# A change to a kernel

A Trainium2 kernel in Tile for eight cores. Each change is traced through the code before it is run; then its result is given, and at the end why.

## The inputs

From the reference program:

~~~python
D_MODEL = 1024
BATCH = 1
SEQ = 1024
DEPTH = 1
GLA_HEADS = 4
GLA_DK = 64
GLA_DV = 128
GLA_GATE_RANK = 16
GLA_GATE_TEMP = 16.0
GLA_CHUNK = 64
SWA_HEADS = 8
SWA_KV_HEADS = 2
SWA_HEAD_DIM = 64
SWA_WINDOW = 128
SWA_BLOCK = 128
PEER_HEADS = 8
PEER_N_KEYS = 128
PEER_N_EXPERTS = PEER_N_KEYS * PEER_N_KEYS
PEER_QUERY_DIM = 256
PEER_TOPK = 16
PEER_TOKEN_BLOCK = 128
RMS_EPS = 1e-6
GLA_QK_WIDTH = GLA_HEADS * GLA_DK
GLA_WIDTH = GLA_HEADS * GLA_DV
SWA_WIDTH = SWA_HEADS * SWA_HEAD_DIM
SWA_KV_WIDTH = SWA_KV_HEADS * SWA_HEAD_DIM
MIX_WIDTH = GLA_WIDTH + SWA_WIDTH
IN_WIDTH = 2 * GLA_QK_WIDTH + GLA_WIDTH + GLA_GATE_RANK + GLA_WIDTH + SWA_WIDTH + 2 * SWA_KV_WIDTH
kernel_name = "hymba_gla_swa_peer_adaln"
_drawn_inputs = setup_float32
def setup_float32(seed: int = 0) -> dict:
    key = jax.random.key(0)
    ks = jax.random.split(key, 24)
    f32 = jnp.float32
    n = lambda k, shape, sc: (jax.random.normal(k, shape, f32) * sc)
    gain = lambda k, shape: 1.0 + 0.02 * jax.random.normal(k, shape, f32)
    half = PEER_QUERY_DIM // 2
    return {
        "x": n(ks[0], (BATCH, SEQ, D_MODEL), 1.0),
        "c": n(ks[1], (BATCH, D_MODEL), 1.0),
        "w_ada": n(ks[2], (DEPTH, D_MODEL, 6 * D_MODEL), 0.5 * D_MODEL ** -0.5),
        "b_ada": n(ks[3], (DEPTH, 6 * D_MODEL), 0.02),
        "norm1_g": gain(ks[4], (DEPTH, D_MODEL)),
        "norm2_g": gain(ks[5], (DEPTH, D_MODEL)),
        "w_in": n(ks[6], (DEPTH, D_MODEL, IN_WIDTH), D_MODEL ** -0.5),
        "w_gla_alpha": n(ks[7], (DEPTH, GLA_GATE_RANK, GLA_QK_WIDTH), GLA_GATE_RANK ** -0.5),
        "b_gla_alpha": n(ks[8], (DEPTH, GLA_QK_WIDTH), 0.1),
        "gla_norm_g": gain(ks[9], (DEPTH, GLA_WIDTH)),
        "swa_sinks": n(ks[10], (DEPTH, SWA_HEADS), 0.5),
        "swa_norm_g": gain(ks[11], (DEPTH, SWA_WIDTH)),
        "w_out": n(ks[12], (DEPTH, MIX_WIDTH, D_MODEL), MIX_WIDTH ** -0.5),
        "w_peer_q": n(ks[13], (DEPTH, D_MODEL, PEER_HEADS * PEER_QUERY_DIM), D_MODEL ** -0.5),
        "peer_keys_1": n(ks[14], (DEPTH, PEER_N_KEYS, half), half ** -0.5),
        "peer_keys_2": n(ks[15], (DEPTH, PEER_N_KEYS, half), half ** -0.5),
        "peer_u": n(ks[16], (DEPTH, PEER_N_EXPERTS, D_MODEL), D_MODEL ** -0.5),
        "peer_v": n(ks[17], (DEPTH, PEER_N_EXPERTS, D_MODEL), 0.2),
        "final_g": gain(ks[18], (D_MODEL,)),
    }
def setup_float32(seed=0):
    import zlib
    import numpy as np
    out = dict(_drawn_inputs(seed))
    spreads = {}
    factors = {'norm1_g': 7.195,
     'norm2_g': 64.0,
     'b_gla_alpha': 8.0,
     'gla_norm_g': 22.964,
     'swa_sinks': 200.0,
     'swa_norm_g': 64.0,
     'final_g': 26.028}
    for name, (base, spread) in spreads.items():
        noise = np.random.default_rng([zlib.crc32(name.encode()), seed]).standard_normal(out[name].shape)
        drawn = base * np.exp(spread * noise) if base else spread * noise
        out[name] = __import__('jax').numpy.asarray(drawn.astype(out[name].dtype))
    for name, factor in factors.items():
        out[name] = (out[name] * factor).astype(out[name].dtype)
    return out
def setup_inputs():
    return {k: jnp.asarray(v).astype(jnp.bfloat16) for k, v in setup_float32(0).items()}
~~~

## The kernel

This version passes the check below. Parts that the changes do not touch are left out, as marked.

~~~python
import numpy as np
import concourse.bass as bass
from concourse import mybir
BF = mybir.dt.bfloat16
F32 = mybir.dt.float32
I32 = mybir.dt.int32
AF = mybir.ActivationFunctionType
OP = mybir.AluOpType
AX = mybir.AxisListType
CORES = ("core_a", "core_b", "hbm")
GROUPS = [list(range(8))]
P = 128
NEG = -3.0e38
def input_shard_spec():
    return {
        "w_ada": (None, None, CORES),
        "b_ada": (None, CORES),
        "peer_u": (None, CORES, None),
        "peer_v": (None, CORES, None),
    }
def _cand_pairs():
    return [(i, j) for i in range(16) for j in range(16) if (i + 1) * (j + 1) <= 16]
def kernel(tc, ins, outs):
    nc = tc.nc
    out = outs[0]
    A = {k: v for k, v in ins.items()}
    q = np.arange(128)[:, None]
    kk = np.arange(256)[None, :]
    dist = q + 128 - kk
    valid = (dist >= 0) & (dist < 128)
    slopes = 2.0 ** (-(np.arange(8) + 1.0))
    base = np.where(valid[:, None, :], -slopes[None, :, None] * dist[:, None, :], -1e30)
    base0 = base.copy()
    base0[:, :, :128] = -1e30
    swa_np = np.stack([base0] + [base] * 7).astype(np.float32)
    swa_tab = nc.inline_tensor(swa_np.reshape(8 * 128, 2048), name="swa_bias_tab")
    pm_tab = nc.inline_tensor(np.tril(np.ones((8, 8)), -1).astype(np.float32), name="prefix_tab")
    causal_np = (np.arange(128)[:, None] <= np.arange(128)[None, :]).astype(np.float32)
    causal_tab = nc.inline_tensor(causal_np, name="causal_tab")
    ident_tab = nc.inline_tensor(np.eye(128, dtype=np.float32), name="ident_tab")
    pairs = _cand_pairs()
    NCAND = len(pairs)
# ... lines 43 to 45 left out
    es = ExitStack()
    with es:
        const = es.enter_context(tc.sbuf_pool(name="const", bufs=1))
        ps = es.enter_context(tc.psum_pool(name="ps", bufs=1))
        utp = es.enter_context(tc.sbuf_pool(name="utp", bufs=1))
        slots = es.enter_context(tc.sbuf_pool(name="slots", bufs=1, side="right"))
        def mm_tile(name="mm"):
            return ps.tile([P, 512], F32, name=name, tag="mm", bufs=4)
        def tp_tile(name="tp"):
            return ps.tile([P, 1024], BF, name=name, tag="tp", bufs=2)
        def acc_tile(name="acc"):
            return ps.tile([P, 512], F32, name=name, tag="acc", bufs=2)
        def xchg(dst, src, repeat=None, rearrange=None):
            with tc.collective(replica_groups=GROUPS, shared_outs=[dst], sems=1) as cc:
                (recv,) = cc.sems
                inc = cc.remote_dma_broadcast_einops(dst, src, remote_sem=recv, repeat=repeat, rearrange=rearrange)
                cc.wait_inc(recv, inc, acquire=[dst])
        pid = nc.sync.partition_id()
        identf = const.tile([P, P], F32, name="identf")
        nc.scalar.dma_start(out=identf[:], in_=ident_tab[:, :])
        identb = const.tile([P, P], BF, name="identb")
        nc.vector.tensor_copy(identb[:], identf[:])
        onesb = const.tile([P, P], BF, name="onesb")
        nc.vector.memset(onesb[:], 1.0)
        eps = const.tile([P, 1], F32, name="eps")
        nc.vector.memset(eps[:], 1e-6)
        cols = const.tile([P, 40], F32, name="cols")
        modc = const.tile([P, 48], F32, name="modc")
        gs1 = const.tile([P, 8], F32, name="gs1")
        gs2 = const.tile([P, 8], F32, name="gs2")
        x1T = const.tile([P, 8, P], F32, name="x1T")
        h2T = const.tile([P, 8, P], BF, name="h2T")
        UT = utp.tile([P, 8, 2048], BF, name="UT", tag="ut")
        def rs_exp(dst, src, tmp, scale):
            nc.scalar.activation(tmp, src, AF.Ln, bias=eps[:, 0:1], scale=scale)
            nc.scalar.activation(dst, tmp, AF.Exp, scale=-0.5)
        fr = tc.sbuf_pool(name="front", bufs=1)
        front = fr.__enter__()
        xn = front.tile([P, 2, 1024], BF, name="xn")
        xf = A["x"][0]
        nc.sync.dma_start(out=xn[:, 0, :], in_=xf[bass.ds(((pid + 7) % 8) * 128, 128), :])
        nc.sync.dma_start(out=xn[:, 1, :], in_=xf[bass.ds(pid * 128, 128), :])
        rows = front.tile([40, P], BF, name="rows")
        for r0, nr, name in ((0, 8, "c"), (8, 8, "norm1_g"), (16, 8, "norm2_g"), (24, 4, "gla_norm_g"),
                             (28, 4, "swa_norm_g"), (32, 2, "b_gla_alpha"), (34, 6, "b_ada")):
            nc.scalar.dma_start(out=rows[r0:r0 + nr, :], in_=A[name][0].rearrange("(r p) -> r p", p=P))
        wada = slots.tile([P, 8, 768], BF, name="wada", tag="ws")
        wsrc = A["w_ada"][0].rearrange("(k p) n -> p k n", p=P)
        nc.sync.dma_start(out=wada[:, 0:4, :], in_=wsrc[:, 0:4, :])
        nc.sync.dma_start(out=wada[:, 4:8, :], in_=wsrc[:, 4:8, :])
        win = slots.tile([P, 8, 2320], BF, name="win", tag="big")
        isrc = A["w_in"][0].rearrange("(k p) n -> p k n", p=P)
        walpha = front.tile([16, 256], BF, name="walpha")
        nc.scalar.dma_start(out=walpha[:], in_=A["w_gla_alpha"][0])
        for a, b in ((0, 512), (512, 1040), (1552, 2320), (1040, 1552)):
            nc.sync.dma_start(out=win[:, :, a:b], in_=isrc[:, :, a:b])
        bias_s = front.tile([P, 8, 256], F32, name="bias_s")
        nc.sync.dma_start(out=bias_s[:].rearrange("p h k -> p (h k)"), in_=swa_tab[bass.ds(pid * 128, 128), :])
        causal = front.tile([P, P], F32, name="causal")
        nc.scalar.dma_start(out=causal[:], in_=causal_tab[:, :])
        pmask = front.tile([P, 8], F32, name="pmask")
        nc.sync.dma_start(out=pmask[:], in_=pm_tab[bass.ds(pid, 1), :].squeeze(0).partition_broadcast(P))
        sinkb = front.tile([P, 8], BF, name="sinkb")
        nc.scalar.dma_start(out=sinkb[:], in_=A["swa_sinks"][0].partition_broadcast(P))
        cps = tp_tile("cps")
        nc.tensor.transpose(cps[:, 0:40], rows[:, :], identb[0:40, 0:40])
        nc.vector.tensor_copy(cols[:], cps[:, 0:40])
        ccol = cols[:, 0:8]
        sc1 = front.tile([P, 8], F32, name="sc1")
# ... lines 115 to 119 left out
        ck = front.tile([P, 8, 2], BF, name="ck")
# ... lines 121 to 127 left out
        modm = front.tile([P, 6], F32, name="modm")
# ... lines 129 to 131 left out
        modall = front.tile([P, 8, 6], F32, name="modall")
        xchg(modall[:], modm[:], repeat="R p f -> S p R f")
        nc.vector.tensor_copy(modc[:], modall[:].rearrange("p r f -> p (r f)"))
        shift1, scale1, gate1 = modc[:, 0:8], modc[:, 8:16], modc[:, 16:24]
        shift2, scale2, gate2 = modc[:, 24:32], modc[:, 32:40], modc[:, 40:48]
        nc.vector.scalar_tensor_tensor(gs1[:], scale1, 1.0, cols[:, 8:16], OP.add, OP.mult)
        nc.vector.scalar_tensor_tensor(gs2[:], scale2, 1.0, cols[:, 16:24], OP.add, OP.mult)
        xT = front.tile([P, 8, 256], BF, name="xT")
        sq = front.tile([P, 8, 256], BF, name="sq")
# ... lines 141 to 150 left out
        rsb = front.tile([P, 256], F32, name="rsb")
        rst = front.tile([P, 256], F32, name="rst")
        rs_exp(rsb[:], ssq[:, 0:256], rst[:], 1.0 / 1024)
        hT = front.tile([P, 8, 2, 256], BF, name="hT")
        for k in range(8):
            xr = front.tile([P, 256], F32, name="xr", tag="xr", bufs=4)
# ... lines 157 to 160 left out
        OWN = slice(128, 256)
        def projT(dst, lhs, tok):
            n = 0
            for k in range(8):
                for s in range(2):
                    nc.tensor.matmul(dst, lhs(k), hT[:, k, s, tok], start=(n == 0), stop=(n == 15))
                    n += 1
        def proj(dst, a, b, tok):
            n = 0
            for k in range(8):
                for s in range(2):
                    nc.tensor.matmul(dst, hT[:, k, s, tok], win[:, k, a:b], start=(n == 0), stop=(n == 15))
                    n += 1
# ... lines 174 to 179 left out
        aT = front.tile([16, P], F32, name="aT")
        nc.vector.tensor_copy(aT[:], pA[0:16, 0:128])
        walf = front.tile([16, 256], F32, name="walf")
# ... lines 183 to 186 left out
        kT = front.tile([P, 2, P], F32, name="kT")
        nc.vector.tensor_copy(kT[:].rearrange("p a b -> p (a b)"), pK[:, 0:256])
        qT = front.tile([P, 2, P], F32, name="qT")
        nc.scalar.activation(qT[:].rearrange("p a b -> p (a b)"), pK[:, 256:512], AF.Copy, scale=0.125)
        za = front.tile([P, 2, P], F32, name="za")
        zm = front.tile([P, 2, P], F32, name="zm")
# ... lines 193 to 199 left out
        cs = front.tile([P, 2, P], F32, name="cs")
        onesf = front.tile([P, P], F32, name="onesf")
# ... lines 202 to 206 left out
        vg = front.tile([P, 512], F32, name="vg")
        nc.scalar.copy(vg[:], pV[:])
        pay = front.tile([P, 260], F32, name="pay")
        nc.vector.tensor_copy(pay[:, 256:258], cs[:, :, 127])
        nc.vector.memset(pay[:, 258:260], 0.0)
        last = front.tile([P, 2], F32, name="last")
        nc.vector.tensor_scalar(last[:], cs[:, :, 127], 1.0 / 16, None, OP.mult)
        kh = front.tile([P, 2, P], F32, name="kh")
# ... lines 215 to 220 left out
        khT = front.tile([P, 256], F32, name="khT")
# ... lines 222 to 227 left out
        allst = front.tile([P, 8, 260], F32, name="allst")
        xchg(allst[:], pay[:], repeat="R p f -> S p R f")
        qsp = front.tile([P, 8, P], F32, name="qsp")
        nc.gpsimd.memset(qsp[:], 0.0)
        pQ = mm_tile("pQ")
        for j in range(4):
# ... lines 234 to 242 left out
        ksT = front.tile([P, 256], F32, name="ksT")
# ... lines 244 to 247 left out
        vs = front.tile([P, 256], BF, name="vs")
# ... lines 249 to 251 left out
        rg = front.tile([P, 512], F32, name="rg")
        sil = front.tile([P, 512], F32, name="sil")
        nc.vector.tensor_copy(rg[:], pR[:])
        nc.vector.tensor_scalar(sil[:], rg[:], -1.0, 80.0, OP.mult, OP.min)
        nc.scalar.activation(sil[:], sil[:], AF.Exp)
        nc.vector.tensor_scalar(sil[:], sil[:], 1.0, None, OP.add)
        nc.vector.reciprocal(sil[:], sil[:])
        nc.gpsimd.tensor_mul(sil[:], sil[:], rg[:])
        sink = front.tile([P, 8], F32, name="sink")
        nc.vector.tensor_copy(sink[:], sinkb[:])
        scs = bias_s
        mx = front.tile([P, 8], F32, name="mx")
        for hp in range(4):
            pSc = mm_tile("pSc")
            for u in range(2):
                h = 2 * hp + u
                nc.tensor.matmul(pSc[:, 256 * u:256 * u + 256], qsp[:, h, :], ksT[:], start=True, stop=True)
            nc.vector.tensor_tensor(scs[:, 2 * hp:2 * hp + 2, :].rearrange("p a b -> p (a b)"), pSc[:],
                                    bias_s[:, 2 * hp:2 * hp + 2, :].rearrange("p a b -> p (a b)"), OP.add)
            nc.vector.tensor_reduce(mx[:, 2 * hp:2 * hp + 2], scs[:, 2 * hp:2 * hp + 2, :], AX.X, OP.max)
        nc.vector.tensor_tensor(mx[:], mx[:], sink[:], OP.max)
        nmx = front.tile([P, 8], F32, name="nmx")
        nc.vector.tensor_scalar(nmx[:], mx[:], -1.0, None, OP.mult)
        esink = front.tile([P, 8], F32, name="esink")
        nc.vector.tensor_add(esink[:], sink[:], nmx[:])
        nc.scalar.activation(esink[:], esink[:], AF.Exp)
        pexp = front.tile([P, 8, 256], BF, name="pexp")
        den = front.tile([P, 8], F32, name="den")
# ... lines 280 to 283 left out
        pT = front.tile([P, 16, P], BF, name="pT")
# ... lines 285 to 296 left out
        osw = front.tile([P, 8, 64], F32, name="osw")
        nc.vector.tensor_tensor(osw[:], pO[:].rearrange("p (h d) -> p h d", d=64),
                                den[:].unsqueeze(2).to_broadcast([P, 8, 64]), OP.mult)
        junk = front.tile([P, 512], F32, name="junk")
        sss = front.tile([P, 1], F32, name="sss")
        nc.scalar.activation(junk[:], osw[:].rearrange("p a b -> p (a b)"), AF.Square, accum_out=sss[:])
        rss = front.tile([P, 1], F32, name="rss")
        rs_exp(rss[:], sss[:], sss[:], 1.0 / 512)
        mixo = front.tile([P, 1024], BF, name="mixo")
        nc.vector.tensor_scalar(mixo[:, 512:1024], osw[:].rearrange("p a b -> p (a b)"), rss[:, 0:1], None, OP.mult)
        mid = cs[:].rearrange("p a (i t) -> p a i t", t=32)[:, :, :, 15]
        qi = front.tile([P, 2, 4, 32], F32, name="qi")
# ... lines 309 to 312 left out
        qpad = front.tile([P, 2, 2, P], F32, name="qpad")
        qbp = front.tile([P, 2, 2, P], F32, name="qbp")
        nc.gpsimd.memset(qpad[:], 0.0)
        nc.gpsimd.memset(qbp[:], 0.0)
        qe = front.tile([P, 2, P], F32, name="qe")
# ... lines 318 to 322 left out
        ki = front.tile([P, 2, 4, P], F32, name="ki")
# ... lines 324 to 333 left out
        at = front.tile([P, 4, P], F32, name="at")
        nc.vector.tensor_tensor(at[:], pAt[:].rearrange("p (h t) -> p h t", t=P),
                                causal[:].unsqueeze(1).to_broadcast([P, 4, P]), OP.mult)
        bm = front.tile([P, 2, 8], F32, name="bm")
        nc.vector.tensor_tensor(bm[:], allst[:, :, 256:258].rearrange("p r a -> p a r"),
                                pmask[:].unsqueeze(1).to_broadcast([P, 2, 8]), OP.mult)
        pr = front.tile([P, 2, 8], F32, name="pr")
        for p in range(2):
            nc.vector.tensor_tensor_scan(pr[:, p, :], onesf[:, 0:8], bm[:, p, :], 0.0, OP.mult, OP.add)
        wst = front.tile([P, 2, 8], F32, name="wst")
# ... lines 344 to 346 left out
        state = front.tile([P, 2, P], F32, name="state")
        for p in range(2):
            nc.vector.tensor_scalar(state[:, p, :], allst[:, 0, 128 * p:128 * p + 128], wst[:, p, 0:1], None, OP.mult)
            for r in range(1, 7):
                nc.vector.scalar_tensor_tensor(state[:, p, :], allst[:, r, 128 * p:128 * p + 128], wst[:, p, r:r + 1],
                                               state[:, p, :], OP.mult, OP.add)
        pG = acc_tile("pG")
        for h in range(4):
# ... lines 355 to 357 left out
        ssg = front.tile([P, 4], F32, name="ssg")
        rsg = front.tile([P, 4], F32, name="rsg")
# ... lines 360 to 362 left out
        for h in range(4):
            nc.vector.scalar_tensor_tensor(mixo[:, 128 * h:128 * h + 128], pG[:, 128 * h:128 * h + 128], rsg[:, h:h + 1],
                                           sil[:, 128 * h:128 * h + 128], OP.mult, OP.mult)
        wout = slots.tile([P, 8, 1024], BF, name="wout", tag="ws")
        nc.sync.dma_start(out=wout[:], in_=A["w_out"][0].rearrange("(k p) n -> p k n", p=P))
        oT = front.tile([P, 8, P], BF, name="oT")
# ... lines 369 to 376 left out
        sq2 = front.tile([P, 8, P], BF, name="sq2")
        for jj in range(2):
# ... lines 379 to 392 left out
        rs2 = front.tile([P, P], F32, name="rs2")
        rs2t = front.tile([P, P], F32, name="rs2t")
        rs_exp(rs2[:], ss2[:, 0:128], rs2t[:], 1.0 / 1024)
        for j in range(8):
            ht = front.tile([P, P], F32, name="ht", tag="ht", bufs=3)
            nc.vector.scalar_tensor_tensor(ht[:], x1T[:, j, :], gs2[:, j:j + 1], rs2[:], OP.mult, OP.mult)
            nc.scalar.activation(h2T[:, j, :], ht[:], AF.Identity, bias=shift2[:, j:j + 1])
        usrc = A["peer_u"][0].rearrange("(e p) d -> p e d", p=P)
        for e in range(16):
            un = front.tile([P, 1024], BF, name="un", tag="un", bufs=3)
            nc.sync.dma_start(out=un[:], in_=usrc[:, e, :])
            ups = tp_tile("ups")
            for k in range(8):
                nc.tensor.transpose(ups[:, 128 * k:128 * k + 128], un[:, 128 * k:128 * k + 128], identb[:])
            cp = nc.scalar.copy if e % 2 else nc.vector.tensor_copy
            cp(UT[:, :, 128 * e:128 * e + 128], ups[:].rearrange("p (k t) -> p k t", t=P))
        keysT = const.tile([P, 2, P], BF, name="keysT")
        kn = front.tile([P, 2, P], BF, name="kn")
        nc.scalar.dma_start(out=kn[:, 0, :], in_=A["peer_keys_1"][0])
        nc.scalar.dma_start(out=kn[:, 1, :], in_=A["peer_keys_2"][0])
        kps = tp_tile("kps")
        for s in range(2):
            nc.tensor.transpose(kps[:, 128 * s:128 * s + 128], kn[:, s, :], identb[:])
        nc.vector.tensor_copy(keysT[:].rearrange("p a b -> p (a b)"), kps[:, 0:256])
        wq = slots.tile([P, 8, 2048], BF, name="wq", tag="big")
        qsrc = A["w_peer_q"][0].rearrange("(k p) n -> p k n", p=P)
        for s in range(4):
            nc.sync.dma_start(out=wq[:, :, 512 * s:512 * s + 512], in_=qsrc[:, :, 512 * s:512 * s + 512])
        fr.__exit__(None, None, None)
        b2 = es.enter_context(tc.sbuf_pool(name="back", bufs=1))
        h2all = b2.tile([P, 8, 8, P], BF, name="h2all")
        xchg(h2all[:], h2T[:], repeat="R p k t -> S p R k t")
        iota_i = b2.tile([P, P], I32, name="iota_i")
        nc.gpsimd.iota(iota_i[:], pattern=[[1, P]], base=0, channel_multiplier=0)
        iotab = b2.tile([P, P], BF, name="iotab")
        nc.gpsimd.iota(iotab[:], pattern=[[1, P]], base=0, channel_multiplier=0, allow_small_or_imprecise_dtypes=True)
        codei = b2.tile([P, NCAND], I32, name="codei")
        nc.scalar.dma_start(out=codei[:], in_=code_tab[0].partition_broadcast(P))
        qTp = b2.tile([P, 16, P], BF, name="qTp")
        pk = b2.tile([P, 16, P], F32, name="pk", tag="r8")
# ... lines 433 to 447 left out
        v = b2.tile([P, 16, 16], F32, name="v")
        for c in range(16):
            tmpv = b2.tile([P, P], F32, name="tmpv", tag="tmpv", bufs=2)
# ... lines 451 to 453 left out
        ixi = b2.tile([P, 16, 16], I32, name="ixi")
        nc.vector.tensor_scalar(ixi[:], v[:].bitcast(I32), 127, None, OP.bitwise_and)
        ixb = b2.tile([P, 8, 2, 16], BF, name="ixb")
        nc.vector.tensor_copy(ixb[:].rearrange("p h s i -> p (h s) i"), ixi[:])
        vv = v[:].rearrange("p (h s) i -> p h s i", s=2)
        cand = b2.tile([P, 8, NCAND], F32, name="cand")
# ... lines 460 to 468 left out
        sel = b2.tile([P, 8, 16], F32, name="sel")
        for h in range(8):
            tmpc = b2.tile([P, NCAND], F32, name="tmpc", tag="tmpc", bufs=2)
# ... lines 472 to 474 left out
        rij = b2.tile([P, 2, 8, 16], I32, name="rij")
# ... lines 476 to 478 left out
        rijb = b2.tile([P, 2, 8, 16], BF, name="rijb")
        nc.vector.tensor_copy(rijb[:], rij[:])
        ge = b2.tile([P, 8, 16], F32, name="ge")
        nc.vector.tensor_tensor(ge[:], sel[:], sel[:, :, 0:1].to_broadcast([P, 8, 16]), OP.subtract)
        nc.scalar.activation(ge[:], ge[:], AF.Exp)
        gsum = b2.tile([P, 8], F32, name="gsum")
        nc.vector.tensor_reduce(gsum[:], ge[:], AX.X, OP.add)
        nc.vector.reciprocal(gsum[:], gsum[:])
        nc.vector.tensor_tensor(ge[:], ge[:], gsum[:].unsqueeze(2).to_broadcast([P, 8, 16]), OP.mult)
        ee = b2.tile([P, 2, 8, 16], F32, name="ee")
        for s in range(2):
            oh = b2.tile([P, 8, 16, 16], BF, name="oh", tag="oh", bufs=1)
            nc.vector.tensor_tensor(oh[:], iotab[:, 0:16].unsqueeze(1).unsqueeze(1).to_broadcast([P, 8, 16, 16]),
                                    rijb[:, s].unsqueeze(3).to_broadcast([P, 8, 16, 16]), OP.is_equal)
            nc.vector.tensor_tensor(oh[:], oh[:], ixb[:, :, s, :].unsqueeze(2).to_broadcast([P, 8, 16, 16]), OP.mult)
            nc.vector.tensor_reduce(ee[:, s], oh[:], AX.X, OP.add)
        pT3 = acc_tile("pT3")
        nc.tensor.transpose(pT3[:, 0:128], ee[:, 0].rearrange("p a b -> p (a b)"), identf[:])
        nc.tensor.transpose(pT3[:, 128:256], ee[:, 1].rearrange("p a b -> p (a b)"), identf[:])
        nc.tensor.transpose(pT3[:, 256:384], ge[:].rearrange("p a b -> p (a b)"), identf[:])
        egT = b2.tile([P, 3, P], F32, name="egT")
        nc.vector.tensor_copy(egT[:].rearrange("p a b -> p (a b)"), pT3[:, 0:384])
        Gr = []
        for ch in range(4):
            gsend = slots.tile([P, 8, 16, 32], BF, name="gsend", tag="gs", bufs=1)
            gv = gsend[:].rearrange("p s e t -> p (s e) t")
            for q4 in range(8):
                pg = acc_tile("pg")
                for i in range(4):
                    t = 32 * ch + 4 * q4 + i
                    o2 = b2.tile([P, P], BF, name="o2", tag="o2", bufs=4)
                    nc.vector.tensor_scalar(o2[:], iotab[:], egT[:, 1, t:t + 1], None, OP.is_equal)
                    o1 = b2.tile([P, P], BF, name="o1", tag="o1", bufs=4)
                    nc.vector.tensor_scalar(o1[:], iotab[:], egT[:, 0, t:t + 1], egT[:, 2, t:t + 1], OP.is_equal, OP.mult)
                    nc.tensor.matmul(pg[:, 128 * i:128 * i + 128], o2[:], o1[:], start=True, stop=True)
                nc.scalar.copy(gv[:, :, 4 * q4:4 * q4 + 4], pg[:].rearrange("p (t e) -> p e t", e=P))
            gr = b2.tile([P, 8, 16, 32], BF, name="gr", tag="gr", bufs=3)
            xchg(gr[:], gsend[:], rearrange="R p S e t -> S p R e t")
            Gr.append(gr)
        GA = b2.tile([P, 2, 16, 8, 64], BF, name="GA")
        for hf in range(2):
            for e in range(16):
                pu = mm_tile("pu")
# ... lines 522 to 524 left out
                nc.scalar.activation(GA[:, hf, e].rearrange("p r t -> p (r t)"), pu[:], AF.Gelu)
        for ch in range(4):
            for e in range(16):
                w = GA[:, ch // 2, e, :, 32 * (ch % 2):32 * (ch % 2) + 32]
                nc.vector.tensor_tensor(w, w, Gr[ch][:, :, e, :], OP.mult)
        V = slots.tile([P, 16, 1024], BF, name="V", tag="big")
# ... lines 531 to 533 left out
        fgb = b2.tile([P, 1024], BF, name="fgb")
        nc.sync.dma_start(out=fgb[:], in_=A["final_g"][:].partition_broadcast(P))
        pp = utp.tile([P, 4, 8, 8, 64], BF, name="pp", tag="ut")
        for hf in range(2):
            po = pp[:, hf]
            for j in range(8):
                pd = mm_tile("pd")
                for e in range(16):
                    nc.tensor.matmul(pd[:], V[:, e, 128 * j:128 * j + 128], GA[:, hf, e].rearrange("p r t -> p (r t)"),
                                     start=(e == 0), stop=(e == 15))
                nc.scalar.activation(po[:, :, j, :], pd[:].rearrange("p (r t) -> p r t", t=64), AF.Copy, scale=gate2[:, j:j + 1])
            prr = pp[:, 2 + hf]
            xchg(prr[:], po[:], rearrange="R p S j t -> S p R j t")
            fin = []
            for jj in range(2):
                pf = acc_tile("pf")
                for j4 in range(4):
                    j = 4 * jj + j4
                    d = pf[0:64, 128 * j4:128 * j4 + 128]
                    nc.tensor.matmul(d, x1T[:, j, 64 * hf:64 * hf + 64], identf[:], start=True, stop=False)
                    for r in range(8):
                        nc.tensor.matmul(d, prr[:, r, j, :], identb[:], start=False, stop=(r == 7))
                fin.append(pf)
            fj = b2.tile([64, 512], F32, name="fj", tag="fj")
            fs = b2.tile([64, 2], F32, name="fs", tag="fs")
            for jj in range(2):
                nc.scalar.activation(fj[:], fin[jj][0:64, :], AF.Square, accum_out=fs[:, jj:jj + 1])
            f1 = b2.tile([64, 1], F32, name="f1", tag="f1")
            nc.vector.tensor_add(f1[:], fs[:, 0:1], fs[:, 1:2])
            nc.scalar.activation(f1[:], f1[:], AF.Ln, bias=eps[0:64, 0:1], scale=1.0 / 1024)
            nc.scalar.activation(f1[:], f1[:], AF.Exp, scale=-0.5)
            fo = b2.tile([64, 1024], BF, name="fo", tag="fo")
            for jj in range(2):
                nc.vector.scalar_tensor_tensor(fo[:, 512 * jj:512 * jj + 512], fin[jj][0:64, :], f1[:, 0:1],
                                               fgb[0:64, 512 * jj:512 * jj + 512], OP.mult, OP.mult)
            foall = slots.tile([64, 8, 1024], BF, name="foall", tag="ws")
# ... lines 570 to 572 left out
~~~

## The check

Each version is built for the chip and then run in the instruction-level simulator with its race detector on. The run must end, and the outputs must be finite and agree with the reference within bounds. A version can fail by a data race, a semaphore race, a deadlock, NaN or inf, wrong values, a read of memory that it has not written, or a refusal by the build. The simulator fills memory that was never written with NaN and refuses most reads of bytes that still belong to an earlier tile. Tile gives a tile its slot at its first write; tiles of one tag take their slots in the order in which the code first writes them, while other ready work may be reordered; a deadlock over slots is found when the kernel is built.

## Change 1, to the kernel above

~~~diff
--- before.py
+++ after.py
@@ -28,12 +28,11 @@
     kk = np.arange(256)[None, :]
     dist = q + 128 - kk
     valid = (dist >= 0) & (dist < 128)
-    slopes = 2.0 ** (-(np.arange(8) + 1.0))
-    base = np.where(valid[:, None, :], -slopes[None, :, None] * dist[:, None, :], -1e30)
+    base = np.where(valid, -dist, -1e30)
     base0 = base.copy()
-    base0[:, :, :128] = -1e30
+    base0[:, :128] = -1e30
     swa_np = np.stack([base0] + [base] * 7).astype(np.float32)
-    swa_tab = nc.inline_tensor(swa_np.reshape(8 * 128, 2048), name="swa_bias_tab")
+    swa_tab = nc.inline_tensor(swa_np.reshape(8 * 128, 256), name="swa_bias_tab")
     pm_tab = nc.inline_tensor(np.tril(np.ones((8, 8)), -1).astype(np.float32), name="prefix_tab")
     causal_np = (np.arange(128)[:, None] <= np.arange(128)[None, :]).astype(np.float32)
     causal_tab = nc.inline_tensor(causal_np, name="causal_tab")
@@ -50,9 +49,11 @@
         utp = es.enter_context(tc.sbuf_pool(name="utp", bufs=1))
         slots = es.enter_context(tc.sbuf_pool(name="slots", bufs=1, side="right"))
         def mm_tile(name="mm"):
-            return ps.tile([P, 512], F32, name=name, tag="mm", bufs=4)
+            return ps.tile([P, 512], F32, name=name, tag="mm", bufs=3)
         def tp_tile(name="tp"):
             return ps.tile([P, 1024], BF, name=name, tag="tp", bufs=2)
+        def tu_tile(dt=BF, name="tu"):
+            return ps.tile([P, 1024 if dt == BF else 512], dt, name=name, tag="tu", bufs=1)
         def acc_tile(name="acc"):
             return ps.tile([P, 512], F32, name=name, tag="acc", bufs=2)
         def xchg(dst, src, repeat=None, rearrange=None):
@@ -60,6 +61,11 @@
                 (recv,) = cc.sems
                 inc = cc.remote_dma_broadcast_einops(dst, src, remote_sem=recv, repeat=repeat, rearrange=rearrange)
                 cc.wait_inc(recv, inc, acquire=[dst])
+                return cc.last_trigger
+        def after(later, earlier, sync=True):
+            tc.add_manual_dep(later.ins, earlier.ins.name, mybir.DependencyInfo(
+                mybir.DependencyClass.Sync if sync else mybir.DependencyClass.NoSync, mybir.DependencyReason.DATA))
+        nc.scalar.preload_act_table_set("natural_log_exp_and_others")
         pid = nc.sync.partition_id()
         identf = const.tile([P, P], F32, name="identf")
         nc.scalar.dma_start(out=identf[:], in_=ident_tab[:, :])
@@ -81,32 +87,32 @@
             nc.scalar.activation(dst, tmp, AF.Exp, scale=-0.5)
         fr = tc.sbuf_pool(name="front", bufs=1)
         front = fr.__enter__()
-        xn = front.tile([P, 2, 1024], BF, name="xn")
-        xf = A["x"][0]
-        nc.sync.dma_start(out=xn[:, 0, :], in_=xf[bass.ds(((pid + 7) % 8) * 128, 128), :])
-        nc.sync.dma_start(out=xn[:, 1, :], in_=xf[bass.ds(pid * 128, 128), :])
         rows = front.tile([40, P], BF, name="rows")
-        for r0, nr, name in ((0, 8, "c"), (8, 8, "norm1_g"), (16, 8, "norm2_g"), (24, 4, "gla_norm_g"),
-                             (28, 4, "swa_norm_g"), (32, 2, "b_gla_alpha"), (34, 6, "b_ada")):
-            nc.scalar.dma_start(out=rows[r0:r0 + nr, :], in_=A[name][0].rearrange("(r p) -> r p", p=P))
+        nc.sync.dma_start(out=rows[0:8, :], in_=A["c"][0].rearrange("(r p) -> r p", p=P))
         wada = slots.tile([P, 8, 768], BF, name="wada", tag="ws")
         wsrc = A["w_ada"][0].rearrange("(k p) n -> p k n", p=P)
         nc.sync.dma_start(out=wada[:, 0:4, :], in_=wsrc[:, 0:4, :])
         nc.sync.dma_start(out=wada[:, 4:8, :], in_=wsrc[:, 4:8, :])
-        win = slots.tile([P, 8, 2320], BF, name="win", tag="big")
-        isrc = A["w_in"][0].rearrange("(k p) n -> p k n", p=P)
+        for r0, nr, name in ((8, 8, "norm1_g"), (16, 8, "norm2_g"), (24, 4, "gla_norm_g"),
+                             (28, 4, "swa_norm_g"), (32, 2, "b_gla_alpha"), (34, 6, "b_ada")):
+            nc.scalar.dma_start(out=rows[r0:r0 + nr, :], in_=A[name][0].rearrange("(r p) -> r p", p=P))
+        xn = front.tile([P, 2, 1024], BF, name="xn")
+        xf = A["x"][0]
+        nc.sync.dma_start(out=xn[:, 1, :], in_=xf[bass.ds(pid * 128, 128), :])
+        nc.sync.dma_start(out=xn[:, 0, :], in_=xf[bass.ds(((pid + 7) % 8) * 128, 128), :])
         walpha = front.tile([16, 256], BF, name="walpha")
         nc.scalar.dma_start(out=walpha[:], in_=A["w_gla_alpha"][0])
-        for a, b in ((0, 512), (512, 1040), (1552, 2320), (1040, 1552)):
-            nc.sync.dma_start(out=win[:, :, a:b], in_=isrc[:, :, a:b])
-        bias_s = front.tile([P, 8, 256], F32, name="bias_s")
-        nc.sync.dma_start(out=bias_s[:].rearrange("p h k -> p (h k)"), in_=swa_tab[bass.ds(pid * 128, 128), :])
         causal = front.tile([P, P], F32, name="causal")
         nc.scalar.dma_start(out=causal[:], in_=causal_tab[:, :])
         pmask = front.tile([P, 8], F32, name="pmask")
         nc.sync.dma_start(out=pmask[:], in_=pm_tab[bass.ds(pid, 1), :].squeeze(0).partition_broadcast(P))
         sinkb = front.tile([P, 8], BF, name="sinkb")
         nc.scalar.dma_start(out=sinkb[:], in_=A["swa_sinks"][0].partition_broadcast(P))
+        dneg = front.tile([P, 256], F32, name="dneg")
+        nc.sync.dma_start(out=dneg[:], in_=swa_tab[bass.ds(pid * 128, 128), :])
+        bias_s = front.tile([P, 8, 256], F32, name="bias_s")
+        for h in range(8):
+            nc.gpsimd.tensor_scalar(bias_s[:, h, :], dneg[:], float(2.0 ** -(h + 1)), None, OP.mult)
         cps = tp_tile("cps")
         nc.tensor.transpose(cps[:, 0:40], rows[:, :], identb[0:40, 0:40])
         nc.vector.tensor_copy(cols[:], cps[:, 0:40])
@@ -130,7 +136,30 @@
         nc.vector.tensor_tensor(modm[:], mv[:, :, 0], cols[:, 34:40], OP.add)
         nc.vector.tensor_tensor(modm[:], mv[:, :, 1], modm[:], OP.add)
         modall = front.tile([P, 8, 6], F32, name="modall")
-        xchg(modall[:], modm[:], repeat="R p f -> S p R f")
+        sent = xchg(modall[:], modm[:], repeat="R p f -> S p R f")
+        win = slots.tile([P, 8, 2320], BF, name="win", tag="big")
+        isrc = A["w_in"][0].rearrange("(k p) n -> p k n", p=P)
+        for a, b in ((256, 1040), (0, 256), (1552, 2320), (1040, 1552)):
+            after(nc.sync.dma_start(out=win[:, :, a:b], in_=isrc[:, :, a:b]), sent)
+        usrc = A["peer_u"][0].rearrange("(e p) d -> p e d", p=P)
+        kn = front.tile([P, 2, P], BF, name="kn")
+        after(nc.sync.dma_start(out=kn[:, 0, :], in_=A["peer_keys_1"][0]), sent)
+        after(nc.sync.dma_start(out=kn[:, 1, :], in_=A["peer_keys_2"][0]), sent)
+        keysT = const.tile([P, 2, P], BF, name="keysT")
+        def load_u(e0, n):
+            un = front.tile([P, n, 1024], BF, name="un", tag="un", bufs=3)
+            nc.sync.dma_start(out=un[:], in_=usrc[:, e0:e0 + n, :])
+            return un
+        def turn_u(un, e0, n):
+            for i in range(n):
+                e = e0 + i
+                ups = tu_tile(name="ups")
+                for k in range(8):
+                    nc.tensor.transpose(ups[:, 128 * k:128 * k + 128], un[:, i, 128 * k:128 * k + 128], identb[:])
+                for hh in range(2):
+                    cp = nc.scalar.copy if hh else nc.vector.tensor_copy
+                    cp(UT[:, 4 * hh:4 * hh + 4, 128 * e:128 * e + 128],
+                       ups[:, 512 * hh:512 * hh + 512].rearrange("p (k t) -> p k t", t=P))
         nc.vector.tensor_copy(modc[:], modall[:].rearrange("p r f -> p (r f)"))
         shift1, scale1, gate1 = modc[:, 0:8], modc[:, 8:16], modc[:, 16:24]
         shift2, scale2, gate2 = modc[:, 24:32], modc[:, 32:40], modc[:, 40:48]
@@ -227,6 +256,8 @@
             nc.vector.tensor_copy(pay[64:128, 128 * p:128 * p + 128], pS[64:128, 128:256])
         allst = front.tile([P, 8, 260], F32, name="allst")
         xchg(allst[:], pay[:], repeat="R p f -> S p R f")
+        for e in range(0, 8):
+            turn_u(load_u(e, 1), e, 1)
         qsp = front.tile([P, 8, P], F32, name="qsp")
         nc.gpsimd.memset(qsp[:], 0.0)
         pQ = mm_tile("pQ")
@@ -254,8 +285,8 @@
         nc.vector.tensor_copy(rg[:], pR[:])
         nc.vector.tensor_scalar(sil[:], rg[:], -1.0, 80.0, OP.mult, OP.min)
         nc.scalar.activation(sil[:], sil[:], AF.Exp)
-        nc.vector.tensor_scalar(sil[:], sil[:], 1.0, None, OP.add)
-        nc.vector.reciprocal(sil[:], sil[:])
+        nc.scalar.activation(sil[:], sil[:], AF.Ln, bias=1.0)
+        nc.scalar.activation(sil[:], sil[:], AF.Exp, scale=-1.0)
         nc.gpsimd.tensor_mul(sil[:], sil[:], rg[:])
         sink = front.tile([P, 8], F32, name="sink")
         nc.vector.tensor_copy(sink[:], sinkb[:])
@@ -266,9 +297,10 @@
             for u in range(2):
                 h = 2 * hp + u
                 nc.tensor.matmul(pSc[:, 256 * u:256 * u + 256], qsp[:, h, :], ksT[:], start=True, stop=True)
-            nc.vector.tensor_tensor(scs[:, 2 * hp:2 * hp + 2, :].rearrange("p a b -> p (a b)"), pSc[:],
-                                    bias_s[:, 2 * hp:2 * hp + 2, :].rearrange("p a b -> p (a b)"), OP.add)
-            nc.vector.tensor_reduce(mx[:, 2 * hp:2 * hp + 2], scs[:, 2 * hp:2 * hp + 2, :], AX.X, OP.max)
+            for u in range(2):
+                h = 2 * hp + u
+                nc.vector.tensor_tensor_reduce(scs[:, h, :], pSc[:, 256 * u:256 * u + 256], bias_s[:, h, :], 1.0, NEG,
+                                               OP.add, OP.max, mx[:, h:h + 1])
         nc.vector.tensor_tensor(mx[:], mx[:], sink[:], OP.max)
         nmx = front.tile([P, 8], F32, name="nmx")
         nc.vector.tensor_scalar(nmx[:], mx[:], -1.0, None, OP.mult)
@@ -304,6 +336,8 @@
         rs_exp(rss[:], sss[:], sss[:], 1.0 / 512)
         mixo = front.tile([P, 1024], BF, name="mixo")
         nc.vector.tensor_scalar(mixo[:, 512:1024], osw[:].rearrange("p a b -> p (a b)"), rss[:, 0:1], None, OP.mult)
+        wout = slots.tile([P, 8, 1024], BF, name="wout", tag="ws")
+        nc.sync.dma_start(out=wout[:], in_=A["w_out"][0].rearrange("(k p) n -> p k n", p=P))
         mid = cs[:].rearrange("p a (i t) -> p a i t", t=32)[:, :, :, 15]
         qi = front.tile([P, 2, 4, 32], F32, name="qi")
         nc.gpsimd.tensor_tensor(qi[:], cs[:].rearrange("p a (i t) -> p a i t", t=32),
@@ -350,6 +384,12 @@
             for r in range(1, 7):
                 nc.vector.scalar_tensor_tensor(state[:, p, :], allst[:, r, 128 * p:128 * p + 128], wst[:, p, r:r + 1],
                                                state[:, p, :], OP.mult, OP.add)
+        kps = tu_tile(name="kps")
+        for s in range(2):
+            nc.tensor.transpose(kps[:, 128 * s:128 * s + 128], kn[:, s, :], identb[:])
+        nc.vector.tensor_copy(keysT[:].rearrange("p a b -> p (a b)"), kps[:, 0:256])
+        for e in range(8, 16):
+            turn_u(load_u(e, 1), e, 1)
         pG = acc_tile("pG")
         for h in range(4):
             d = pG[:, 128 * h:128 * h + 128]
@@ -363,8 +403,6 @@
         for h in range(4):
             nc.vector.scalar_tensor_tensor(mixo[:, 128 * h:128 * h + 128], pG[:, 128 * h:128 * h + 128], rsg[:, h:h + 1],
                                            sil[:, 128 * h:128 * h + 128], OP.mult, OP.mult)
-        wout = slots.tile([P, 8, 1024], BF, name="wout", tag="ws")
-        nc.sync.dma_start(out=wout[:], in_=A["w_out"][0].rearrange("(k p) n -> p k n", p=P))
         oT = front.tile([P, 8, P], BF, name="oT")
         ops = tp_tile("ops")
         for k in range(8):
@@ -397,38 +435,23 @@
             ht = front.tile([P, P], F32, name="ht", tag="ht", bufs=3)
             nc.vector.scalar_tensor_tensor(ht[:], x1T[:, j, :], gs2[:, j:j + 1], rs2[:], OP.mult, OP.mult)
             nc.scalar.activation(h2T[:, j, :], ht[:], AF.Identity, bias=shift2[:, j:j + 1])
-        usrc = A["peer_u"][0].rearrange("(e p) d -> p e d", p=P)
-        for e in range(16):
-            un = front.tile([P, 1024], BF, name="un", tag="un", bufs=3)
-            nc.sync.dma_start(out=un[:], in_=usrc[:, e, :])
-            ups = tp_tile("ups")
-            for k in range(8):
-                nc.tensor.transpose(ups[:, 128 * k:128 * k + 128], un[:, 128 * k:128 * k + 128], identb[:])
-            cp = nc.scalar.copy if e % 2 else nc.vector.tensor_copy
-            cp(UT[:, :, 128 * e:128 * e + 128], ups[:].rearrange("p (k t) -> p k t", t=P))
-        keysT = const.tile([P, 2, P], BF, name="keysT")
-        kn = front.tile([P, 2, P], BF, name="kn")
-        nc.scalar.dma_start(out=kn[:, 0, :], in_=A["peer_keys_1"][0])
-        nc.scalar.dma_start(out=kn[:, 1, :], in_=A["peer_keys_2"][0])
-        kps = tp_tile("kps")
-        for s in range(2):
-            nc.tensor.transpose(kps[:, 128 * s:128 * s + 128], kn[:, s, :], identb[:])
-        nc.vector.tensor_copy(keysT[:].rearrange("p a b -> p (a b)"), kps[:, 0:256])
         wq = slots.tile([P, 8, 2048], BF, name="wq", tag="big")
         qsrc = A["w_peer_q"][0].rearrange("(k p) n -> p k n", p=P)
         for s in range(4):
             nc.sync.dma_start(out=wq[:, :, 512 * s:512 * s + 512], in_=qsrc[:, :, 512 * s:512 * s + 512])
         fr.__exit__(None, None, None)
-        b2 = es.enter_context(tc.sbuf_pool(name="back", bufs=1))
+        b2 = es.enter_context(tc.sbuf_pool(name="back", bufs=1, reuse_waits="tile"))
         h2all = b2.tile([P, 8, 8, P], BF, name="h2all")
         xchg(h2all[:], h2T[:], repeat="R p k t -> S p R k t")
         iota_i = b2.tile([P, P], I32, name="iota_i")
         nc.gpsimd.iota(iota_i[:], pattern=[[1, P]], base=0, channel_multiplier=0)
         iotab = b2.tile([P, P], BF, name="iotab")
         nc.gpsimd.iota(iotab[:], pattern=[[1, P]], base=0, channel_multiplier=0, allow_small_or_imprecise_dtypes=True)
+        rank2 = b2.tile([P, 16, 16], BF, name="rank2")
+        nc.gpsimd.iota(rank2[:], pattern=[[1, 16], [0, 16]], base=0, channel_multiplier=0, allow_small_or_imprecise_dtypes=True)
         codei = b2.tile([P, NCAND], I32, name="codei")
         nc.scalar.dma_start(out=codei[:], in_=code_tab[0].partition_broadcast(P))
-        qTp = b2.tile([P, 16, P], BF, name="qTp")
+        qTp = b2.tile([P, 16, P], BF, name="qTp", tag="r4")
         pk = b2.tile([P, 16, P], F32, name="pk", tag="r8")
         for g in range(4):
             pq = mm_tile("pq")
@@ -453,8 +476,6 @@
             nc.vector.max(v[:, c, 8:16], tmpv[:])
         ixi = b2.tile([P, 16, 16], I32, name="ixi")
         nc.vector.tensor_scalar(ixi[:], v[:].bitcast(I32), 127, None, OP.bitwise_and)
-        ixb = b2.tile([P, 8, 2, 16], BF, name="ixb")
-        nc.vector.tensor_copy(ixb[:].rearrange("p h s i -> p (h s) i"), ixi[:])
         vv = v[:].rearrange("p (h s) i -> p h s i", s=2)
         cand = b2.tile([P, 8, NCAND], F32, name="cand")
         pos = 0
@@ -485,32 +506,46 @@
         nc.vector.tensor_reduce(gsum[:], ge[:], AX.X, OP.add)
         nc.vector.reciprocal(gsum[:], gsum[:])
         nc.vector.tensor_tensor(ge[:], ge[:], gsum[:].unsqueeze(2).to_broadcast([P, 8, 16]), OP.mult)
+        ixd = b2.tile([P, 2, 8, 16, 2], BF, name="ixd")
+        for d in range(2):
+            nc.vector.tensor_copy(ixd[:, :, :, :, d], ixi[:].rearrange("p (h s) i -> p s h i", s=2))
         ee = b2.tile([P, 2, 8, 16], F32, name="ee")
-        for s in range(2):
-            oh = b2.tile([P, 8, 16, 16], BF, name="oh", tag="oh", bufs=1)
-            nc.vector.tensor_tensor(oh[:], iotab[:, 0:16].unsqueeze(1).unsqueeze(1).to_broadcast([P, 8, 16, 16]),
-                                    rijb[:, s].unsqueeze(3).to_broadcast([P, 8, 16, 16]), OP.is_equal)
-            nc.vector.tensor_tensor(oh[:], oh[:], ixb[:, :, s, :].unsqueeze(2).to_broadcast([P, 8, 16, 16]), OP.mult)
-            nc.vector.tensor_reduce(ee[:, s], oh[:], AX.X, OP.add)
+        ohs = b2.tile([P, 2, 8, 16, 16], BF, name="ohs", tag="r8b")
+        for s, eng in ((0, nc.vector), (1, nc.gpsimd)):
+            oh = ohs[:, s]
+            nc.vector.tensor_tensor(oh, rank2[:].unsqueeze(1).to_broadcast([P, 8, 16, 16]),
+                              rijb[:, s].unsqueeze(2).to_broadcast([P, 8, 16, 16]), OP.is_equal)
+            ohp = oh.rearrange("p h i (k d) -> p (h i) k d", d=2)
+            eng.tensor_tensor(ohp, ohp, ixd[:, s].rearrange("p h i d -> p (h i) d").unsqueeze(2).to_broadcast([P, 128, 8, 2]), OP.mult)
+            for n in (8, 4, 2):
+                eng.tensor_tensor(oh[:, :, 0:n, :], oh[:, :, 0:n, :], oh[:, :, n:2 * n, :], OP.add)
+            eng.tensor_tensor(ee[:, s], oh[:, :, 0, :], oh[:, :, 1, :], OP.add)
         pT3 = acc_tile("pT3")
         nc.tensor.transpose(pT3[:, 0:128], ee[:, 0].rearrange("p a b -> p (a b)"), identf[:])
         nc.tensor.transpose(pT3[:, 128:256], ee[:, 1].rearrange("p a b -> p (a b)"), identf[:])
         nc.tensor.transpose(pT3[:, 256:384], ge[:].rearrange("p a b -> p (a b)"), identf[:])
-        egT = b2.tile([P, 3, P], F32, name="egT")
-        nc.vector.tensor_copy(egT[:].rearrange("p a b -> p (a b)"), pT3[:, 0:384])
+        egT = b2.tile([P, 3, P, 2], BF, name="egT")
+        for d in range(2):
+            cp = nc.scalar.copy if d else nc.vector.tensor_copy
+            cp(egT[:, :, :, d], pT3[:, 0:384].rearrange("p (a b) -> p a b", b=P))
         Gr = []
         for ch in range(4):
             gsend = slots.tile([P, 8, 16, 32], BF, name="gsend", tag="gs", bufs=1)
             gv = gsend[:].rearrange("p s e t -> p (s e) t")
+            o12 = []
+            for s in range(2):
+                o = b2.tile([P, 32, 64, 2], BF, name="o12", tag=("r8", "r8b")[s])
+                nc.vector.tensor_tensor(o[:], iotab[:].rearrange("p (e d) -> p e d", d=2).unsqueeze(1).to_broadcast([P, 32, 64, 2]),
+                                        egT[:, s, 32 * ch:32 * ch + 32, :].unsqueeze(2).to_broadcast([P, 32, 64, 2]), OP.is_equal)
+                o12.append(o)
+            nc.gpsimd.tensor_tensor(o12[0][:], o12[0][:],
+                                    egT[:, 2, 32 * ch:32 * ch + 32, :].unsqueeze(2).to_broadcast([P, 32, 64, 2]), OP.mult)
             for q4 in range(8):
                 pg = acc_tile("pg")
                 for i in range(4):
-                    t = 32 * ch + 4 * q4 + i
-                    o2 = b2.tile([P, P], BF, name="o2", tag="o2", bufs=4)
-                    nc.vector.tensor_scalar(o2[:], iotab[:], egT[:, 1, t:t + 1], None, OP.is_equal)
-                    o1 = b2.tile([P, P], BF, name="o1", tag="o1", bufs=4)
-                    nc.vector.tensor_scalar(o1[:], iotab[:], egT[:, 0, t:t + 1], egT[:, 2, t:t + 1], OP.is_equal, OP.mult)
-                    nc.tensor.matmul(pg[:, 128 * i:128 * i + 128], o2[:], o1[:], start=True, stop=True)
+                    t = 4 * q4 + i
+                    nc.tensor.matmul(pg[:, 128 * i:128 * i + 128], o12[1][:, t].rearrange("p e d -> p (e d)"),
+                                     o12[0][:, t].rearrange("p e d -> p (e d)"), start=True, stop=True)
                 nc.scalar.copy(gv[:, :, 4 * q4:4 * q4 + 4], pg[:].rearrange("p (t e) -> p e t", e=P))
             gr = b2.tile([P, 8, 16, 32], BF, name="gr", tag="gr", bufs=3)
             xchg(gr[:], gsend[:], rearrange="R p S e t -> S p R e t")
@@ -522,47 +557,51 @@
                 for k in range(8):
                     nc.tensor.matmul(pu[:], UT[:, k, 128 * e:128 * e + 128], h2all[:, :, k, 64 * hf:64 * hf + 64],
                                      start=(k == 0), stop=(k == 7))
-                nc.scalar.activation(GA[:, hf, e].rearrange("p r t -> p (r t)"), pu[:], AF.Gelu)
+                lastgelu = nc.scalar.activation(GA[:, hf, e].rearrange("p r t -> p (r t)"), pu[:], AF.Gelu)
         for ch in range(4):
-            for e in range(16):
-                w = GA[:, ch // 2, e, :, 32 * (ch % 2):32 * (ch % 2) + 32]
-                nc.vector.tensor_tensor(w, w, Gr[ch][:, :, e, :], OP.mult)
+            for r in range(8):
+                w = GA[:, ch // 2, :, r, 32 * (ch % 2):32 * (ch % 2) + 32]
+                nc.vector.tensor_tensor(w, w, Gr[ch][:, r, :, :], OP.mult)
         V = slots.tile([P, 16, 1024], BF, name="V", tag="big")
         vsrc = A["peer_v"][0].rearrange("(e p) d -> p e d", p=P)
         for s in range(4):
             nc.sync.dma_start(out=V[:, 4 * s:4 * s + 4, :], in_=vsrc[:, 4 * s:4 * s + 4, :])
         fgb = b2.tile([P, 1024], BF, name="fgb")
         nc.sync.dma_start(out=fgb[:], in_=A["final_g"][:].partition_broadcast(P))
-        pp = utp.tile([P, 4, 8, 8, 64], BF, name="pp", tag="ut")
+        pp = utp.tile([P, 2, 2, 2, 8, 4, 64], BF, name="pp", tag="ut")
+        warmed = nc.scalar.preload_act_table_set("natural_log_exp_and_others")
+        after(warmed, lastgelu, sync=False)
         for hf in range(2):
-            po = pp[:, hf]
-            for j in range(8):
-                pd = mm_tile("pd")
-                for e in range(16):
-                    nc.tensor.matmul(pd[:], V[:, e, 128 * j:128 * j + 128], GA[:, hf, e].rearrange("p r t -> p (r t)"),
-                                     start=(e == 0), stop=(e == 15))
-                nc.scalar.activation(po[:, :, j, :], pd[:].rearrange("p (r t) -> p r t", t=64), AF.Copy, scale=gate2[:, j:j + 1])
-            prr = pp[:, 2 + hf]
-            xchg(prr[:], po[:], rearrange="R p S j t -> S p R j t")
             fin = []
             for jj in range(2):
+                po = pp[:, 0, hf, jj]
+                for j4 in range(4):
+                    j = 4 * jj + j4
+                    pd = mm_tile("pd")
+                    for e in range(16):
+                        nc.tensor.matmul(pd[:], V[:, e, 128 * j:128 * j + 128], GA[:, hf, e].rearrange("p r t -> p (r t)"),
+                                         start=(e == 0), stop=(e == 15))
+                    nc.scalar.activation(po[:, :, j4, :], pd[:].rearrange("p (r t) -> p r t", t=64), AF.Copy, scale=gate2[:, j:j + 1])
+                prr = pp[:, 1, hf, jj]
+                xchg(prr, po, rearrange="R p S j t -> S p R j t")
                 pf = acc_tile("pf")
                 for j4 in range(4):
                     j = 4 * jj + j4
-                    d = pf[0:64, 128 * j4:128 * j4 + 128]
-                    nc.tensor.matmul(d, x1T[:, j, 64 * hf:64 * hf + 64], identf[:], start=True, stop=False)
+                    nc.tensor.matmul(pf[0:64, 128 * j4:128 * j4 + 128], x1T[:, j, 64 * hf:64 * hf + 64], identf[:],
+                                     start=(j4 == 0), stop=False, skip_group_check=True)
+                for j4 in range(4):
                     for r in range(8):
-                        nc.tensor.matmul(d, prr[:, r, j, :], identb[:], start=False, stop=(r == 7))
+                        nc.tensor.matmul(pf[0:64, 128 * j4:128 * j4 + 128], prr[:, r, j4, :], identb[:], start=False,
+                                         stop=(r == 7), skip_group_check=True)
                 fin.append(pf)
-            fj = b2.tile([64, 512], F32, name="fj", tag="fj")
+            fo = b2.tile([64, 1024], BF, name="fo", tag="r4")
             fs = b2.tile([64, 2], F32, name="fs", tag="fs")
             for jj in range(2):
-                nc.scalar.activation(fj[:], fin[jj][0:64, :], AF.Square, accum_out=fs[:, jj:jj + 1])
+                nc.scalar.activation(fo[:, 512 * jj:512 * jj + 512], fin[jj][0:64, :], AF.Square, accum_out=fs[:, jj:jj + 1])
             f1 = b2.tile([64, 1], F32, name="f1", tag="f1")
             nc.vector.tensor_add(f1[:], fs[:, 0:1], fs[:, 1:2])
             nc.scalar.activation(f1[:], f1[:], AF.Ln, bias=eps[0:64, 0:1], scale=1.0 / 1024)
             nc.scalar.activation(f1[:], f1[:], AF.Exp, scale=-0.5)
-            fo = b2.tile([64, 1024], BF, name="fo", tag="fo")
             for jj in range(2):
                 nc.vector.scalar_tensor_tensor(fo[:, 512 * jj:512 * jj + 512], fin[jj][0:64, :], f1[:, 0:1],
                                                fgb[0:64, 512 * jj:512 * jj + 512], OP.mult, OP.mult)
~~~

### Trace

1. The hunks in order:
- Table: `base` becomes [128,256], the slope leaves it, and `swa_tab` is [1024,256].
- PSUM tags: mm drops from 4 to 3, and `tu` is new with 1.
- `xchg` returns `cc.last_trigger`; `after` and a table preload appear.
- Front loads are reordered, `dneg` is new, and GpSimd builds `bias_s`.
- `win`, `kn`, `keysT` and the `un`/UT work move earlier; `win` and `kn` are tied to `sent`.
- `sil` uses Ln/Exp, and the scores use `tensor_tensor_reduce`.
- `wout` moves up.
- The back pool gains `reuse_waits`, `rank2`, `ixd`, `ohs`, a bf16 `egT`, `o12`, and tags r4 and r8b.
- The gating loop runs over r.
- `pp` is reshaped with four exchanges, `pf` keeps one bank group open over four column blocks, and `fo` serves as the Square sink.

2. Bias. Row q of `dneg` holds -dist or -1e30, and `float(2.0 ** -(h + 1))` gives 1/2 for h=0, 1/16 for h=3 and 1/256 for h=7. These are the old slopes. Masked entries become at worst -3.9e27, still far below any score, so Exp gives 0. Core 0 takes rows 0..127, which are `base0` with its first 128 keys masked. The numbers agree.

3. PSUM: mm 3 + tp 2 + tu 1 + acc 2 = 8 banks, and [P,1024] bf16 is 2048 bytes, one bank. First writes in `tu` run ups 0..7, kps, ups 8..15. Each is released after copies that need only PE output, so no slot waits on a later one. The Vector and Scalar halves of one `ups` read the same bank; can they collide? Tile orders pairs of two engines on one bank, which closes it.

4. SBUF outside front and back, per partition. const is 8,100. utp is 32,768. slots is 16,384 (ws) + 37,120 (big) + 8,192 (gs) = 61,696. The sum is 102,564.
Front, printed tiles: through `modall` 13,896; xT, sq, rsb, rst, hT, xr reach 36,424; aT to `cs` 43,080; onesf to `khT` 48,736; allst, qsp, ksT, vs 62,688; rg to pT 75,136; osw to mixo 81,288; qi to ki 91,528; at to rsg 94,824; oT to ht 101,480; un 6,144, kn 512 and dneg 1,024 give 109,160.
The total is 211,724 against about 212,800 (about 208 KiB): about 1,100 bytes remain, less rounding of the small tiles. Left-out lines could hold a tile; none is printed.

5. Back: h2all to codei 17,864; r4 4,096 and r8 8,192 reach 30,152; v, tmpv, ixi, cand, sel, tmpc 35,736; rij to ee 39,864; r8b and egT 49,592; three `gr` 74,168; GA 106,936; fgb and small tiles about 109,000. With 102,564 that is about 211,560, which also fits narrowly.

6. Load order. `win` columns (256,1040), (0,256), (1552,2320), (1040,1552) cover 0..2320 with no gap. They wait on `sent`, which needs `wada` and `rows` but not `win`, so there is no cycle. `load_u` e=3 waits for `un` 0, whose transposes need only its own load, `identb` and the `tu` bank. `wout` reuses ws after `wada`, whose readers precede `sent`. `kn` is loaded before the `kps` transposes and `keysT` before its left-out readers. These close.

7. `sil`: exp(min(-x,80)), Ln of 1 plus that, then Exp of the negative gives 1/(1+e^-x). The largest argument is e^80 = 5.5e34, finite in fp32. Does Ln lose accuracy there? `norm1_g` near 7.2 gives gate values of spread about 7.5, so the extremes lie near 37 or e^37, well short of the clamp. The Trainium skill does not give Ln's error at large arguments; the multiplicative error after Exp is small for ordinary values.

8. Scores. `tensor_tensor_reduce` has one PSUM and one SBUF input, writes `scs[:, h, :]` exactly over its `bias_s` input, and puts the maximum, seeded by NEG, in column h. Loops hp=0..3, u=0,1 fill columns 0..7, each before the `sink` maximum.

9. Selection. `rank2[p,k,i]` = k, so `oh[h,k,slot]` is (rij == k). In `ohp` the merged (h i) is 128 with step 16 and the last 16 split as 8×2. `ixd[:, s]` supplies ix[h,rank] twice. The tree adds n=8: 0..7 += 8..15, then 4, then 2, then ranks 0+1 into fp32 `ee`. One term per slot is nonzero and at most 127, so bf16 is exact. The inputs and outputs of each add are equal or disjoint. GpSimd touches SBUF only.

10. `o12`: `o[t,e,d]` = (iotab[2e+d] == egT[s,t]), both d copies of `egT` being written. At ch=3 the slice is 96..127 and local t runs 0..31. The matmul keeps e2 as lhsT and e1 times the gate as rhs. The gate is now rounded before the product, a single bf16 rounding as before. r8 waits for `pk`, r8b for `ohs`, and each later ch for the earlier matmuls: all earlier work. `gr` has three slots for four chunks; Gr[0] is freed by gating that needs hf=0 Gelu, which does not need Gr[3]. No deadlock follows.

11. Gating by r: GA[:, hf, :, r, 32 columns] is [P,16,32], as is Gr[ch][:, r, :, :]. The eight r cover the same elements as the sixteen e did.

12. `pp` is 2·2·2·8·4·64·2 = 32,768 bytes. `po` and `prr` are [P,8,4,64], distinct for each (hf,jj), so no region is exchanged twice. A peer's early write over UT is held by the collective's `shared_outs` declaration.

13. `pf`. Could one start wipe a neighbour? j4=0 with start clears the bits of the bank in quadrants 0 and 1. j4=1,2,3 without start find clear bits and overwrite, then the 32 remaining matmuls add. The Trainium skill's PSUM page names this idiom, for disjoint columns, and says PSUM writes land in issue order; Tile keeps queue order for two TensorE writes to a bank. The two `pf` of a half use both acc slots and are freed before the next half.

14. `fo`: the Square writes are consumed only through `accum_out`, and both halves are overwritten afterwards by Vector. r4 (4,096) holds 2,048. Lines 570 to 572, which send `fo`, are left out and unchanged.

15. Weighing: no fault follows from the printed lines. The riskiest access is the shared bank group of step 13, closed by the single first start. What stays open is the narrow space of step 4 and `reuse_waits="tile"`, whose effect on reused front bytes is builder behaviour. A pass is expected.

Verdict before the run: it passes the check (chance of passing: 75 in 100).

### Result

The version passed the check.

## Why change 1 passed

A near version was refused by the build:

~~~text
ValueError: Not enough space for pool "back" with 126.5625 kb per partition, max_allocated=0 in MemoryType.SB. There was 107.65625 kb per partition left
Pool allocated at kernel.py:443
~~~

From that version to this one:

~~~diff
--- before.py
+++ after.py
@@ -452,5 +452,5 @@
         codei = b2.tile([P, NCAND], I32, name="codei")
         nc.scalar.dma_start(out=codei[:], in_=code_tab[0].partition_broadcast(P))
-        qTp = b2.tile([P, 16, P], BF, name="qTp")
+        qTp = b2.tile([P, 16, P], BF, name="qTp", tag="r4")
         pk = b2.tile([P, 16, P], F32, name="pk", tag="r8")
         for g in range(4):
@@ -511,9 +511,10 @@
             nc.vector.tensor_copy(ixd[:, :, :, :, d], ixi[:].rearrange("p (h s) i -> p s h i", s=2))
         ee = b2.tile([P, 2, 8, 16], F32, name="ee")
+        ohs = b2.tile([P, 2, 8, 16, 16], BF, name="ohs", tag="r8b")
         for s, eng in ((0, nc.vector), (1, nc.gpsimd)):
-            oh = b2.tile([P, 8, 16, 16], BF, name="oh", tag=f"oh{s}", bufs=1)
-            nc.vector.tensor_tensor(oh[:], rank2[:].unsqueeze(1).to_broadcast([P, 8, 16, 16]),
+            oh = ohs[:, s]
+            nc.vector.tensor_tensor(oh, rank2[:].unsqueeze(1).to_broadcast([P, 8, 16, 16]),
                               rijb[:, s].unsqueeze(2).to_broadcast([P, 8, 16, 16]), OP.is_equal)
-            ohp = oh[:].rearrange("p h i (k d) -> p (h i) k d", d=2)
+            ohp = oh.rearrange("p h i (k d) -> p (h i) k d", d=2)
             eng.tensor_tensor(ohp, ohp, ixd[:, s].rearrange("p h i d -> p (h i) d").unsqueeze(2).to_broadcast([P, 128, 8, 2]), OP.mult)
             for n in (8, 4, 2):
@@ -534,5 +535,5 @@
             o12 = []
             for s in range(2):
-                o = b2.tile([P, 32, 64, 2], BF, name="o12", tag=f"o{s}", bufs=1)
+                o = b2.tile([P, 32, 64, 2], BF, name="o12", tag=("r8", "r8b")[s])
                 nc.vector.tensor_tensor(o[:], iotab[:].rearrange("p (e d) -> p e d", d=2).unsqueeze(1).to_broadcast([P, 32, 64, 2]),
                                         egT[:, s, 32 * ch:32 * ch + 32, :].unsqueeze(2).to_broadcast([P, 32, 64, 2]), OP.is_equal)
@@ -594,13 +595,12 @@
                                          stop=(r == 7), skip_group_check=True)
                 fin.append(pf)
-            fj = b2.tile([64, 512], F32, name="fj", tag="fj")
+            fo = b2.tile([64, 1024], BF, name="fo", tag="r4")
             fs = b2.tile([64, 2], F32, name="fs", tag="fs")
             for jj in range(2):
-                nc.scalar.activation(fj[:], fin[jj][0:64, :], AF.Square, accum_out=fs[:, jj:jj + 1])
+                nc.scalar.activation(fo[:, 512 * jj:512 * jj + 512], fin[jj][0:64, :], AF.Square, accum_out=fs[:, jj:jj + 1])
             f1 = b2.tile([64, 1], F32, name="f1", tag="f1")
             nc.vector.tensor_add(f1[:], fs[:, 0:1], fs[:, 1:2])
             nc.scalar.activation(f1[:], f1[:], AF.Ln, bias=eps[0:64, 0:1], scale=1.0 / 1024)
             nc.scalar.activation(f1[:], f1[:], AF.Exp, scale=-0.5)
-            fo = b2.tile([64, 1024], BF, name="fo", tag="fo")
             for jj in range(2):
                 nc.vector.scalar_tensor_tensor(fo[:, 512 * jj:512 * jj + 512], fin[jj][0:64, :], f1[:, 0:1],
~~~

The easiest place to break was space in `b2`. The near version's build was refused: "back" asked for 126.5625 KB with 107.65625 KB left.

The differing lines are the tags. In the near version these tiles held separate slots: `qTp` 4 KB, `pk` (r8) 8, `oh0` and `oh1` 4 each, `o0` and `o1` 8 each, `fj` 2, `fo` 2, in all 40 KB. Here `tag="r4"` serves `qTp` and `fo`, `("r8", "r8b")[s]` puts the two `o12` tiles on the slots of `pk` and `ohs`, and the Square results go into `fo`, so `fj` is gone. That is 4 + 8 + 8 = 20 KB. The request becomes 106.5625 KB, with 1.09375 KB (1,120 bytes) to spare.

The deciding rule, from the Tile code's pool behaviour and the message, is that each tag costs its bufs times its largest tile, and the sum must fit. Sharing stays correct because the users of a slot follow one another: `pk` and `ohs` are finished before `o12`, and each later `ch` rewrites the pair only after the matmuls of the `ch` before it. `fo` comes long after `qTp`. The Square values are never read; only `accum_out` is, before both halves of `fo` are overwritten.

On a chip. No chip run of this version is shown, and a pass in the simulator leaves that open.

The trace in hindsight. The forecast was right. Step 5 decided it: its 108,996 bytes, written "about 109,000", agree with the pool's 106.5625 KB (109,120 bytes), the difference being padding. Steps 10 and 14 closed the slot reuse. One statement is false: step 1 lists `win` among the things that move earlier, but the diff moves its tile from before `walpha`, and its loads from just after it, to after the exchange of `modall`, which is later. Step 6 places those loads correctly, after `sent`, so the verdict does not rest on the slip. The result settles the doubts left in steps 4 and 15: front fits, and `reuse_waits="tile"` raised nothing in this run. Step 4 depended on no tile hiding in left-out lines, step 14 on the unseen store of `fo`, and step 7 guessed the spread of the gate values.

To carry over. When an edit adds large tiles to a nearly full pool, sum each tag once at its largest tile times its bufs, in bytes, and for each tag shared to save space check that the earlier tile's last reader precedes the later tile's first write.
